# A change to a kernel

A Trainium2 kernel in raw Bass. Each change is traced through the code before it is run; then its result is given, and at the end why.

## The inputs

From the reference program:

~~~python
D_MODEL = 1024
BATCH = 1
SEQ = 512
DEPTH = 1
GDN_HEADS = 8
GDN_DK = 128
GDN_DV = 128
GDN_CONV = 4
CHUNK = 64
SC_WIDTH = D_MODEL
SC_CONV = 3
D_FF_RAW = (8 * D_MODEL + 2) // 3
D_FF = (D_FF_RAW + 255) // 256 * 256
EPS = 1e-6
N_MOD = 6
QK_W = GDN_HEADS * GDN_DK
V_W = GDN_HEADS * GDN_DV
QKV_W = 2 * QK_W + V_W
Q_OFF = 0
K_OFF = Q_OFF + QK_W
V_OFF = K_OFF + QK_W
Z_OFF = V_OFF + V_W
A_OFF = Z_OFF + V_W
BETA_OFF = A_OFF + GDN_HEADS
SCB_OFF = BETA_OFF + GDN_HEADS
SCC_OFF = SCB_OFF + SC_WIDTH
SCX_OFF = SCC_OFF + SC_WIDTH
GA_OFF = SCX_OFF + SC_WIDTH
GB_OFF = GA_OFF + D_MODEL
IN_COLS = GB_OFF + D_MODEL
DEPTH_2 = 2
N_MIXERS = 4
NORM_EPS = 1e-6
ROPE_THETA = 10000.0
HEAD_DIM = 64
NEG_INF = -1e30
POOL_WINDOWS = (2, 4, 8, 16)
POOL_GROUP = D_MODEL // len(POOL_WINDOWS)
DIFF_HEADS = D_MODEL // (2 * HEAD_DIM)
DIFF_SUBLN_EPS = 1e-5
Q_BLOCK = 128
LRU_WIDTH = D_MODEL
LRU_BLOCKS = D_MODEL // HEAD_DIM
LRU_BLOCK_DIM = LRU_WIDTH // LRU_BLOCKS
LRU_CONV = 4
def setup_inputs(seed=0):
    out = dict(first_inputs(seed))
    for name, value in second_inputs(seed + 1).items():
        if name != "x":
            out[name + "_2"] = value
    return out
def setup_inputs(seed=0):
    import zlib
    import numpy as np
    out = dict(_drawn_inputs(seed))
    spreads = {}
    factors = {'norm1_w': 6.455,
     'gdn_norm_w': 64.0,
     'norm2_w': 64.0,
     'diff_lam_q1_2': 4.619,
     'diff_lam_k1_2': 3.298,
     'diff_lam_k2_2': 2.911,
     'ffn_conv_b_2': 4.737,
     'gdn_a_log': 3.138}
    for name, (base, spread) in spreads.items():
        noise = np.random.default_rng([zlib.crc32(name.encode()), seed]).standard_normal(out[name].shape)
        drawn = base * np.exp(spread * noise) if base else spread * noise
        out[name] = jnp.asarray(drawn.astype(out[name].dtype))
    for name, factor in factors.items():
        out[name] = (out[name] * factor).astype(out[name].dtype)
    return out
~~~

## The kernel

This version passes the check below. Parts that the changes do not touch are left out, as marked.

~~~python
from contextlib import ExitStack
import numpy as np
import concourse.bass as bass
from concourse import mybir
F32, F32R, I32 = mybir.dt.float32, mybir.dt.float32r, mybir.dt.int32
ALU = mybir.AluOpType
ACT = mybir.ActivationFunctionType
AX_X = mybir.AxisListType.X
MULT, ADD, SUB = ALU.mult, ALU.add, ALU.subtract
P = 128
T = 512
D = 1024
KD = D // P
NC = T // P
H = 8
FF = 2816
KF = FF // P
UPS = KF // 2
RING = 4
WINDOWS = (2, 4, 8, 16)
BAND = P + WINDOWS[-1]
LEVELS = 6
EPS = 1e-6
SUBLN_EPS = 1e-5
LAM_INIT = 0.8 - 0.6 * float(np.exp(-0.3))
Q0, K0, V0, Z0 = 0, D, 2 * D, 3 * D
AB0 = 4 * D
SCB0 = AB0 + 2 * H
SCC0, SCX0 = SCB0 + D, SCB0 + 2 * D
GA0, GB0 = SCB0 + 3 * D, SCB0 + 4 * D
# ... lines 31 to 33 left out
V_FCW = (256, 384)
# ... lines 35 to 43 left out
S_MS, S_RSTD, S_KSQ, S_KSS, S_KN = 8, 12, 16, 20, 24
# ... lines 45 to 48 left out
S_MAX, S_NEG, S_SUM, S_REC, S_L = 16, 20, 24, 28, 32
W_GAIN, W_CROSS, W_SHIFT, W_SQ = 3, 4, 5, 6
def constants():
# ... lines 52 to 69 left out
    for n in range(NC):
        for g, w in enumerate(WINDOWS):
            first, last = np.maximum(t - w // 2, 0), np.minimum(t + w // 2, T)
# ... lines 73 to 77 left out
def band_span(n, g):
    half = WINDOWS[g] // 2
# ... lines 80 to 84 left out
        self.before = n0 + step * i
# ... lines 86 to 91 left out
    def tile(self, t, i):
        return Tile(self.tile0 + t, self.tiles, i) if self.times > 1 else Tile(self.tile0 + t)
# ... lines 94 to 127 left out
HEAD_FILL.update(kb_rows=2, x_pairs=3, o_turn=2)
# ... lines 129 to 153 left out
def block_kernel(nc, a, out):
    x_kept = nc.dram_tensor("x_kept", (P, KD, T), F32, kind="Internal").ap()
    stream = Stream()
    AB = stream.stage(1, [0])
    QKVZ = stream.stage(4, [1, 7, 6, 0])
    HEAD = stream.stage(8, [0, 1, 0, 7, 1, 0, 6, 1], H - 1)
    LAST = stream.stage(12, [0, 1] * 6)
    GATE = stream.stage(8, [0, 1] * 4, 2)
    WO = stream.stage(4, [5, 6, 0, 1], 2)
    UP = [stream.stage(4, [0, 1, 5, 6], UPS)]
    DOWN = [stream.stage(12, [0, 1] * 2, 2)]
# ... lines 165 to 167 left out
    ATT_Q = stream.stage(3, [5, 6, 0])
# ... lines 169 to 185 left out
    AB_LINKS = 26
    O_BANK = (3, 5, 3, 5)
    Z_BANK = {(0, 0): 4, (1, 0): 7, (2, 0): 5, (3, 0): 6, (0, 1): 0, (1, 1): 1, (2, 1): 4, (3, 1): 7}
    ctx = ExitStack()
    with ctx:
        place = [(nc.sbuf_base + 63) // 64 * 64]
        def sb(name, shape, dt=F32, at=None):
            size = int(np.prod(shape[1:])) * 4
            off = place[0] if at is None else at
            if at is None:
                place[0] += size
            assert off + size <= nc.sbuf_usable_end, (name, off + size, nc.sbuf_usable_end)
            return nc.alloc_sbuf_tensor_at(name, list(shape), dt, offset=off)
# ... lines 199 to 206 left out
        masks = sb("masks", [P, LEVELS, P])
# ... lines 208 to 211 left out
        cact = sb("cact", [P, 2, KD])
# ... lines 213 to 218 left out
        work = place[0] = (place[0] + 63) // 64 * 64
# ... lines 220 to 223 left out
        end = nc.sbuf_usable_end // 64 * 64
# ... lines 225 to 227 left out
        x_tok = sb("x_tok", [P, NC, D], at=wide)
        pack = sb("pack", [P, 4, P], at=wide + 16384)
        ada0 = sb("ada0", [P, KD, 2 * D], at=wide + 18432)
        ada0_sum = sb("ada0_sum", [P, 2 * D], at=wide + 18432 + 65536)
        ab_f = sb("ab_f", [P, T], at=wide)
        ab = [sb(f"ab{n}", [P, NC, 2 * H], at=wide + 2048 + 256 * n) for n in range(7)]
        og_hi = sb("og_hi", [P, H, T], F32R, at=end - 65536)
# ... lines 235 to 248 stand in the diff
        yb = sb("yb", [P, T], at=work + 32768)
        act_hi = sb("act_hi", [P, KF, T], F32R, at=wide)
        act_lo = sb("act_lo", [P, KF, T], F32R, at=wide + 2048 * KF)
        bands = sb("bands", [P, NC, len(WINDOWS), BAND], at=wide)
        z_tok = sb("z_tok", [P, NC, D], at=wide + 9216)
        shift_z = sb("shift_z", [P, D], at=wide + 25600)
        cross, scaled_sq = tmp[:, 0], tmp[:, 1]
        names = ["swap", "rot", "v_f", "o_s", "o_n", "o_sq"]
        at = {n: sb("at_" + n, [P, T], at=wide + 2048 * j) for j, n in enumerate(names)}
        at.update({n: sb("at_" + n, [P, T], at=wide + 4096 * KF + 2048 * j) for j, n in enumerate(("cos", "sin"))})
# ... lines 259 to 261 left out
        at.update({n: sb("at_" + n, [P, T], F32R, at=wide + 2048 * (6 + j)) for j, n in enumerate(split_names)})
# ... lines 263 to 269 left out
        o_tok = sb("o_tok", [P, NC, D], at=h_hi_at)
        ps = ctx.enter_context(nc.psum_tensor("ps", [P, 8, T], F32))
        def bank(b):
            return ps[:, b, :]
# ... lines 274 to 277 left out
        def part(v, n):
            return v[:, P * n:P * n + P]
        def spread(col):
            return col.unsqueeze(2).to_broadcast([P, NC, P])
        def every(tile128):
            return tile128.unsqueeze(1).to_broadcast([P, NC, P])
        def col4(c):
            return small[:, c:c + NC]
        def dyn(buf, m):
            if isinstance(m, int):
                return buf[:, m]
            return buf[:, bass.ds(m, 1), :].rearrange("p o t -> p (o t)")
        def col(buf, c):
            return buf[:, c:c + 1] if isinstance(c, int) else buf[:, bass.ds(c, 1)]
        def head_cols(tok, c):
            if isinstance(c, int):
                return tok[:, :, c]
            return tok[:, :, bass.ds(c, 1)].rearrange("p n o -> p (n o)")
# ... lines 296 to 299 left out
        tile_done = sem("tile_done")
# ... lines 301 to 307 left out
        ada0_own, ab_act, ab_dve, ab_pe = sem("ada0_own"), sem("ab_act"), sem("ab_dve"), sem("ab_pe")
# ... lines 309 to 314 left out
        cv_act, cv_dve, sc_dve = sem("cv_act"), sem("cv_dve"), sem("sc_dve")
        ada_land = [sem("ada_land0"), sem("ada_land1")]
        ada_own = sem("ada_own")
# ... lines 318 to 344 left out
        w_in, w_ada, w_ada_f = rows(a["w_in"][0]), rows(a["w_ada"][0]), rows(a["w_ada_f"])
        w_gdn, w_sc, w_o = rows(a["w_gdn_proj"][0]), rows(a["w_sc_out"][0]), rows(a["w_o"][0])
        w_up = [rows(w) for w in (a["w_ffn_in"][0], a["ffn_w_up_2"][0], a["ffn_w_up_2"][1])]
        w_dn = [rows(w) for w in (a["w_ffn_out"][0], a["ffn_w_down_2"][0], a["ffn_w_down_2"][1])]
        pool_w = a["pool_w_2"][0].rearrange("g (k p) c -> p g k c", p=P)
        w_qkv, w_ao = rows(a["diff_w_qkv_2"][0]), a["diff_w_o_2"][0]
        out_t = out[0].rearrange("(n p) d -> p n d", p=P)
# ... lines 352 to 357 stand in the diff
            def load(tile, src, blocks=KD):
                if tile.n0 >= 2:
                    sp.wait_ge(lo_ready, tile.before - 1)
                sp.dma_start(raw[:, tile.raw, 0:blocks, 0:src.shape[-1]], src).then_inc(w_landed[tile.raw], 16)
            def cols(w, start, k0=0, k=KD):
                return w[:, k0:k0 + k, bass.ds(start, P)]
            sp.dma_start(x_tok[:], a["x"][0].rearrange("(n p) d -> p n d", p=P)).then_inc(x_in, 16)
            for first, src in vectors[9:]:
                sp.dma_start(pack[first % P:first % P + src.shape[0], first // P, :], src).then_inc(pack_in, 16)
            sp.wait_ge(pro_dve, 1)
            load(AB.tile(0, 0), w_in[:, :, AB0:AB0 + 2 * H])
            load(QKVZ.tile(0, 0), cols(w_in, Q0))
            for k in range(KD):
                sp.dma_start(ada0[:, k], w_ada[:, k, 0:2 * D]).then_inc(ada_in[k], 16)
            load(QKVZ.tile(1, 0), cols(w_in, K0))
            load(QKVZ.tile(2, 0), cols(w_in, V0))
            sp.dma_start(masks[:], a["const_masks"]).then_inc(masks_in, 16)
            load(QKVZ.tile(3, 0), cols(w_in, Z0))
# ... lines 376 to 388 stand in the diff
                    load(GATE.tile(2 * m + 1, i), cols(w_gdn, (i + 1) * (4 * P) + (m - 4) * P))
            with sp.Fori(0, 2) as i:
                for m in range(4):
                    load(WO.tile(m, i), cols(w_o, i * (4 * P) + m * P))
            def feed_forward(f):
                with sp.Fori(0, UPS) as i:
                    for j in range(2):
                        load(UP[f].tile(2 * j, i), cols(w_up[f], i * (2 * P) + j * P))
                        load(UP[f].tile(2 * j + 1, i), cols(w_up[f], i * (2 * P) + (FF + j * P)))
                with sp.Fori(0, 2) as i:
                    for m in range(4):
                        for c in range(3):
                            k = min(KD, KF - KD * c)
                            load(DOWN[f].tile(3 * m + c, i), cols(w_dn[f], i * (4 * P) + m * P, KD * c, k), k)
            feed_forward(0)
            for t in range(2):
                tile = POOLW.tile(t, 0)
                sp.wait_ge(lo_ready, tile.before - 1)
                dst = raw[:, tile.raw].rearrange("p (g k e) c -> p (g k) (e c)", g=2, k=2)
                sp.dma_start(dst, pool_w[:, 2 * t:2 * t + 2].rearrange("p g k c -> p (g k) c"))\
                  .then_inc(w_landed[tile.raw], 16)
            sp.wait_ge(tile_done, DOWN[0].tile(9, 1).before + 1)
            sp.dma_start(bands[:], a["const_bands"]).then_inc(bands_in, 16)
            sp.dma_start(pos_i[0:1, :], a["positions_2"].rearrange("(o t) -> o t", o=1)).then_inc(pos_in, 16)
            for n, name in enumerate(("diff_lam_q1_2", "diff_lam_k1_2", "diff_lam_q2_2", "diff_lam_k2_2")):
                sp.dma_start(lam_in[:, n // 2, n % 2], a[name]).then_inc(lam_in_s, 16)
            feed_forward(1)
            for t, which in enumerate((1, 0, 2)):
                load(ATT_Q.tile(t, 0), cols(w_qkv, which * D))
            for h, stage in enumerate([ATT_0] + ATT_H):
                for t, which in enumerate((1, 0, 2)):
                    load(stage.tile(t, 0), cols(w_qkv, (h + 1) * P + which * D))
            for m in range(KD):
                load(ATT_7.tile(m, 0), cols(rows(w_ao), m * P, 0, H - 1), H - 1)
            tile = ATT_WO.tile(0, 0)
            sp.wait_ge(lo_ready, tile.before - 1)
            sp.dma_start(raw[:, tile.raw], w_ao[(H - 1) * P:H * P, :].rearrange("p (m c) -> p m c", c=P))\
              .then_inc(w_landed[tile.raw], 16)
            feed_forward(2)
            for n in range(NC):
                for half, ready in enumerate((fin_dve, fin_act)):
                    cs = slice(T * half, T * half + T)
                    sp.wait_ge(ready, n + 1)
                    sp.dma_start(out_t[:, n, cs], o_tok[:, n, cs]).then_inc(out_done, 16)
            sp.wait_ge(out_done, 16 * KD)
        @block.gpsimd
        def _(pool):
            minus_half = small[:, S_HALF:S_HALF + 1].to_broadcast([P, NC])
            done = {"own": 0, "sum": 0}
            def add_square(m):
                if m == 0:
                    nc.gpsimd.tensor_tensor(sq_sum[:], x[:, m], x[:, m], MULT).then_inc(sq_done, 1)
                else:
                    pool.wait_ge(sq_done, done["sum"])
                    nc.gpsimd.tensor_tensor(sq_tmp[:], x[:, m], x[:, m], MULT).then_inc(sq_own, 1)
                    done["own"] += 1
                    pool.wait_ge(sq_own, done["own"])
                    nc.gpsimd.tensor_tensor(sq_sum[:], sq_sum[:], sq_tmp[:], ADD).then_inc(sq_done, 1)
                done["sum"] += 1
# ... lines 448 to 450 left out
            def sum_seven(stage):
                for m in range(KD - 1):
                    b, before = stage.out(m % 4, m // 4)
                    pool.wait_ge(out_used[b], before + 1)
                    add_square(m)
            pool.wait_ge(pro_dve, 2)
# ... lines 457 to 489 stand in the diff
                    if n >= 2:
                        pool.wait_ge(g_pe, step(PE_STEPS, f"y{n - 2}", h))
# ... lines 492 to 500 stand in the diff
                pool.wait_ge(g_pe, step(PE_STEPS, "ada_turns", h))
            pool.wait_ge(masks_in, 16)
# ... lines 503 to 513 stand in the diff
                nc.gpsimd.dma_start(x[:, ms], x_kept[:, ms]).then_inc(x_back[half], 16)
            pool.wait_ge(mix_lo, KD)
            sum_seven(WO)
            factor(N_FFN)
            sum_seven(DOWN[0])
            factor(N_OUT1)
            pool.wait_ge(pl_mean, 1)
# ... lines 521 to 533 left out
        def _(act):
# ... lines 535 to 546 left out
            def weighted(m):
                b, before = DOWN[0].out(m % 4, m // 4)
                act.wait_ge(out_used[b], before + 1)
                nc.scalar.activation(h_hi[:, m], x[:, m], ACT.Copy, scale=col(wsc[:, W_GAIN], m)).then_inc(pl_hi, 1)
                if m >= 3:
                    act.wait_ge(pl_scaled, m - 2)
                nc.scalar.activation(tmp[:, 2 + m % 2] if m else scaled_sq, x[:, m], ACT.Square,
                                     scale=col(wsc[:, 2], m)).then_inc(pl_sq, 1)
# ... lines 555 to 561 left out
            def unnormed_hi(r, gain, m):
                nc.scalar.activation(h_hi[:, m], x[:, m], ACT.Copy, scale=col(vec, gain + m)).then_inc(n_hi, 1)
# ... lines 564 to 566 left out
            def square(r, m):
                if m >= 6:
                    act.wait_ge(fsq_add, (KD - 2) * DVE_SUMS.index(r) + 1)
                nc.scalar.activation(tmp[:, m % 6], x[:, m], ACT.Square).then_inc(fsq_act, 1)
            def square_last(stage):
                b, before = stage.out(3, 1)
                act.wait_ge(out_used[b], before + 1)
                nc.scalar.activation(tmp[:, 5], x[:, KD - 1], ACT.Square).then_inc(sq_last, 1)
            def final_weighted(m):
# ... lines 576 to 579 left out
                nc.scalar.activation(tmp[:, m % 4], x[:, m], ACT.Copy, scale=col(vec, V_FIN + m)).then_inc(fin_x, 1)
# ... lines 581 to 591 left out
            for first, src in vectors[:9]:
                act.dma_start(pack[first % P:first % P + src.shape[0], first // P, :], src).then_inc(pack_in, 16)
            act.wait_ge(pro_dve, 2)
            act.dma_start(small[0:H, S_DT:S_DT + 1], a["gdn_dt_bias"][0].rearrange("(p o) -> p o", o=1)).then_inc(ab_in, 16)
            act.dma_start(alog[:], a["gdn_a_log"].to_broadcast([P, H])).then_inc(ab_in, 16)
            act.wait_ge(pro_dve, 3)
            nc.scalar.activation(cact[:, 0], vec[:, V_C:V_C + KD], ACT.Tanh, scale=0.5).then_inc(pro_act, 1)
# ... lines 599 to 613 left out
            def decay_exp():
                act.wait_ge(ab_dve, 1)
                nc.scalar.activation(ab[1][:], ab[0][:], ACT.Abs).then_inc(ab_act, 1)
                act.wait_ge(ab_act, 1)
                nc.scalar.activation(ab[1][:], ab[1][:], ACT.Exp, scale=-1.0).then_inc(ab_act, 1)
# ... lines 619 to 625 left out
            def conv_tanh(stage, t, i, n, hh):
                b, before = stage.out(t, i)
                act.wait_ge(out_used[b], before + 1)
                if not (isinstance(hh, int) and hh == 0 and n == 0):
                    act.wait_ge(cv_dve, 10 * hh + 3 * n)
                nc.scalar.activation(gd["th"][:], conv_bufs[n][:], ACT.Tanh, scale=0.5).then_inc(cv_act, 1)
            def z_tile(stage, t, i, hh):
                b, before = stage.out(t, i)
                act.wait_ge(tile_done, stage.tile(t, i).before + 1)
                nc.scalar.activation(gd["z_g"][:], bank(b), ACT.Copy, scale=small[:, S_GNW:S_GNW + 1]).then_inc(cv_act, 1)
                act.wait_ge(cv_dve, 10 * hh + 9)
                nc.scalar.activation(gd["th"][:], bank(b), ACT.Tanh, scale=0.5).then_inc(out_used[b], 1)
# ... lines 638 to 649 left out
            act.wait_ge(ab_dve, AB_LINKS)
# ... lines 651 to 653 left out
            def second_gate(m):
                if m == 0:
                    act.wait_ge(x_saved, 16)
                b, before = next_tile(LAST, 4 + m, 0)
                nc.scalar.activation(gb_t[:, m], bank(b), ACT.Tanh, scale=0.5).then_inc(out_used[b], 1)
            def head(stage, i, h):
                more = stage is HEAD
# ... lines 661 to 666 left out
                def first_gate():
                    b, before = next_tile(stage, 3, i)
                    nc.scalar.activation(dyn(ga_t, h), bank(b), ACT.Tanh, scale=0.5).then_inc(out_used[b], 1)
                after_pe("kv_tokens")
                for n in range(NC):
                    k_sq = nc.scalar.activation(part(gd["y_t"], n), part(bank(2), n), ACT.Square,
# ... lines 673 to 675 left out
                nc.scalar.activation(gd["dec"][:], gd["dec"][:], ACT.Exp).then_inc(g_act, 1)
                nc.scalar.activation(col4(S_EG), head_cols(g_tok, h), ACT.Exp).then_inc(g_act, 1)
                after_dve("g_left")
                nc.scalar.activation(gd["y_t"][:], bank(4), ACT.Exp).then_inc(g_act, 1)
                nc.scalar.activation(col4(S_ELAST), chunks(bank(4))[:, :, P - 1], ACT.Exp).then_inc(g_act, 1)
                nc.scalar.activation(col4(S_ELEFT), col4(S_LEFT), ACT.Exp).then_inc(g_act, 1)
                ahead(0)
                b, before = stage.out(0, i)
                act.wait_ge(tile_done, stage.tile(0, i).before + 1)
                nc.scalar.activation(gd["cc"][:], bank(b), ACT.Copy).then_inc(out_used[b], 1)
# ... lines 686 to 693 stand in the diff
                    after_pe(f"u{n}")
                    nc.scalar.activation(gd["u_t"][:], bank(6), ACT.Copy).then_inc(g_act, 1)
                    if more and n == 0:
                        after_dve("q_g")
                        conv_tap(stage, 1, i, 0, h + 1)
                        ahead(1)
                    if more and n == 1:
# ... lines 701 to 703 left out
                    if more and n == 2:
                        conv_tanh(stage, 2, i, 1, h + 1)
                    if more and n == 3:
                        conv_tap(stage, 3, i, 2, h + 1)
                        ahead(3)
                    if more and n == 4:
                        conv_tanh(stage, 3, i, 2, h + 1)
                    if more and n == LEVELS - 1:
                        ahead(4)
                    if not more and n <= 1:
                        ahead(n + 1)
                    if not more and n == 2:
                        first_gate()
                    if not more and n >= 4:
                        second_gate(n - 4)
                after_pe("w")
                nc.scalar.activation(gd["x_t"][:], bank(7), ACT.Copy).then_inc(g_act, 1)
                if more:
                    ahead(5)
                else:
                    second_gate(2)
# ... lines 725 to 731 stand in the diff
                    b, before = stage.out(6, i)
                    act.wait_ge(tile_done, stage.tile(6, i).before + 1)
                    nc.scalar.activation(dyn(ga_t, h), bank(b), ACT.Tanh, scale=0.5).then_inc(out_used[b], 1)
                else:
                    second_gate(4)
                after_dve("o_gate")
                nc.scalar.activation(dyn(og_hi, h), gd["low_d"][:], ACT.Copy).then_inc(g_act, 1)
                if more:
# ... lines 740 to 744 left out
            with act.Fori(0, H - 1) as h:
                head(HEAD, h, h)
            head(LAST, 0, H - 1)
            act.wait_ge(out_used[LAST.out(2, 0)[0]], LAST.out(2, 0)[1] + 1)
# ... lines 749 to 752 left out
            with act.Fori(0, 2) as i:
# ... lines 754 to 762 left out
            def rope_tables():
# ... lines 764 to 767 left out
                nc.scalar.activation(at["cos"][:], tmp[:, 1], ACT.Sin, bias=small[:, S_PI2:S_PI2 + 1], scale=-1.0)\
                  .then_inc(rp_act, 1)
            def feed_forward(f):
                base = 0 if f == 0 else 2 * UPS + 4 * UPS * (f - 1)
                own = 4 * UPS * (f - 1)
                with act.Fori(0, UPS) as i:
                    for j in range(2):
                        if f == 0:
                            b, before = next_tile(UP[f], 2 * j, i)
                            nc.scalar.activation(tmp[:, j], bank(b), ACT.Tanh, scale=0.5).then_inc(f_act, 1)
                        else:
# ... lines 779 to 781 left out
                            nc.scalar.activation(tmp[:, 2 + j], tmp[:, j], ACT.Identity,
                                                 bias=col(vec, 2 * i + (V_FCB + KF * (f - 1) + j)),
                                                 scale=col(vec, 2 * i + (V_FCW[f - 1] + KF + j))).then_inc(f_act, 1)
                            act.wait_ge(f_dve, 4 * i + (own + 2 * j + 2))
# ... lines 786 to 850 left out
            def att_head(stage, h, nxt):
# ... lines 852 to 854 left out
                def exp(q):
# ... lines 856 to 858 left out
                    for c in range(2):
                        s = 2 * (q % 2) + c
                        e = nc.scalar.activation(prob[:, q % 2, c], bank(2 + s), ACT.Exp, bias=small[:, S_NEG + s:S_NEG + s + 1],
                                                 scale=0.125, accum_out=small[:, S_SUM + s:S_SUM + s + 1])
# ... lines 863 to 889 left out
                nc.scalar.activation(at["o_s"][:], bank(7), ACT.Copy, scale=small[:, S_SUB:S_SUB + 1]).then_inc(t_act, 1)
                nc.scalar.activation(at["o_sq"][:], bank(7), ACT.Square).then_inc(t_act, 1)
# ... lines 892 to 899 left out
                act.wait_ge(t_dve, step(ATT_DVE, "scale", h))
# ... lines 901 to 921 left out
        def _(dve):
# ... lines 923 to 959 left out
            def mean_squares(r):
                dve.wait_ge(n_pe, 2 * r + 1)
                nc.vector.tensor_scalar(col4(S_MS), bank(2)[:, 0:NC], EPS, None, ADD).then_inc(n_dve, 1)
# ... lines 963 to 968 left out
            def normed_shift(r, scale, shift, late=None):
# ... lines 970 to 974 left out
                for m in range(KD):
                    if m >= 4:
                        dve.wait_ge(h_ready, split_base(r) + m - 3)
                    nc.vector.scalar_tensor_tensor(tmp[:, 2 + m % 4], x[:, m], scale(m), bank(3), MULT, MULT).then_inc(n_ht, 1)
# ... lines 979 to 997 left out
            nc.vector.scalar_tensor_tensor(cact[:, 1], cact[:, 0], 1.0, vec[:, V_C:V_C + KD], ADD, MULT).then_inc(pro_dve, 1)
            dve.wait_ge(pro_dve, 4)
            nc.vector.tensor_scalar(cact[:, 1], cact[:, 1], 0.5, None, MULT).then_inc(pro_dve, 1)
# ... lines 1001 to 1006 left out
            for k in range(KD):
                src = ada0[:, k, T:4 * T]
                dve.wait_ge(ada_in[k], 16)
                if k == 0:
                    nc.vector.tensor_scalar(total, src, cact[:, 1, k:k + 1], None, MULT).then_inc(ada0_own, 1)
                else:
                    dve.wait_ge(ada0_own, k)
                    nc.vector.scalar_tensor_tensor(total, src, cact[:, 1, k:k + 1], total, MULT, ADD).then_inc(ada0_own, 1)
                if k == 3:
                    dve.wait_ge(x_sq, 1)
                    nc.vector.tensor_scalar(col4(S_MS), col4(S_SQX), 1.0 / D, EPS, MULT, ADD).then_inc(n_dve, 1)
# ... lines 1018 to 1033 left out
            def link(ins):
                ins.then_inc(ab_dve, 1)
                links[0] += 1
                dve.wait_ge(ab_dve, links[0])
            def conv_taps(stage, t, i, n, hh):
# ... lines 1039 to 1041 left out
                for d in (1, 2, 3):
                    if d > 1:
                        dve.wait_ge(cv_dve, 10 * hh + 3 * n + d - 1)
                    nc.vector.scalar_tensor_tensor(buf[:, d:T], bank(b)[:, 0:T - d],
                                                   col(vec, hh + (V_CONV + 24 * (3 - d) + 8 * n)), buf[:, d:T], MULT, ADD)\
                      .then_inc(*((cv_dve, 1) if d < 3 else (out_used[b], 1)))
            def conv_silu(n, hh):
                dve.wait_ge(cv_act, 7 * hh + 2 * n + 2)
                nc.vector.scalar_tensor_tensor(conv_bufs[n][:], gd["th"][:], 1.0, conv_bufs[n][:], ADD, MULT).then_inc(cv_dve, 1)
            def z_silu(stage, t, i, hh):
# ... lines 1052 to 1054 left out
                nc.vector.scalar_tensor_tensor(gd["z_g"][:], gd["th"][:], 1.0, gd["z_g"][:], ADD, MULT).then_inc(cv_dve, 1)
# ... lines 1056 to 1099 left out
            def head(stage, i, h):
                more = stage is HEAD
# ... lines 1102 to 1104 left out
                def short_conv():
                    b0, before0 = stage.out(0, i)
                    b, before = stage.out(scx, i)
                    dve.wait_ge(cv_dve, 10 * h + (19 if more else 10))
                    dve.wait_ge(out_used[b0], before0 + 1)
                    dve.wait_ge(tile_done, stage.tile(scx, i).before + 1)
                    nc.vector.tensor_tensor(gd["cx"][:], gd["cc"][:], bank(b), MULT).then_inc(out_used[b], 1)
                    dve.wait_ge(out_used[b], before + 1)
                    nc.vector.tensor_scalar(gd["cc"][:], gd["cx"][:], col(vec, h + (V_SCONV + 16)), None, MULT)\
# ... lines 1114 to 1116 left out
                        nc.vector.scalar_tensor_tensor(gd["cc"][:, d:T], gd["cx"][:, 0:T - d],
                                                       col(vec, h + (V_SCONV + 8 * (2 - d))), gd["cc"][:, d:T],
                                                       MULT, ADD).then_inc(sc_dve, 1)
                def short_gate():
# ... lines 1121 to 1123 left out
                    nc.vector.tensor_tensor(dyn(sc_out, h), gd["cc"][:], bank(b), MULT).then_inc(out_used[b], 1)
                def after_pe(name):
                    dve.wait_ge(g_pe, step(PE_STEPS, name, h))
                def after_act(name):
                    dve.wait_ge(g_act, step(ACT_STEPS, name, h))
                def own(name):
# ... lines 1130 to 1132 left out
                nc.vector.tensor_scalar(col4(S_KSS), col4(S_KSQ), 4 * EPS, None, ADD).then_inc(g_dve, 1)
                after_pe("g_rows")
                for n in range(NC):
                    arg = nc.vector.scalar_tensor_tensor(part(gd["dec"], n), part(bank(4), n), col(g_tok[:, n], h),
                                                         cst[:, C_LOW:C_LOW + P], SUB, ALU.min)
# ... lines 1138 to 1144 left out
                nc.vector.tensor_tensor(gd["low_d"][:], gd["dec"][:], bank(7), MULT).then_inc(g_dve, 1)
                own("kb_decay")
                for n in range(NC):
                    low = nc.vector.scalar_tensor_tensor(part(gd["low"], n), part(bank(5), n), small[:, S_KN + n:S_KN + n + 1],
                                                         part(gd["low_d"], n), MULT, MULT)
                low.then_inc(g_dve, 1)
                own("lower")
                nc.vector.tensor_tensor(chunks(gd["u_t"][:]), chunks(gd["low"][:]), every(cst[:, C_L1:C_L1 + P]), MULT)\
                  .then_inc(g_dve, 1)
                own("u_pairs")
                nc.vector.tensor_tensor(chunks(gd["u_t"][:]), chunks(gd["u_t"][:]), every(ident), ADD).then_inc(g_dve, 1)
                after_act("exp_g_rows")
                nc.vector.tensor_tensor(gd["q_g"][:], gd["q_s"][:], gd["y_t"][:], MULT).then_inc(g_dve, 1)
                for n in range(NC):
                    qk = nc.vector.scalar_tensor_tensor(part(gd["qk_t"], n), part(bank(6), n), small[:, S_KN + n:S_KN + n + 1],
                                                        part(gd["dec"], n), MULT, MULT)
                qk.then_inc(g_dve, 1)
                ahead(0)
                for n in range(LEVELS):
                    after_pe(f"y{n}")
                    if n == 0:
                        own("q_g")
                    nc.vector.tensor_tensor(chunks(gd["y_t"][:]), chunks(bank(4)), every(ident), ADD).then_inc(g_dve, 1)
                    if n == 1:
                        after_act("q_squares")
                        nc.vector.tensor_scalar(col4(S_QSQ), col4(S_QSQ), P * EPS * 4 * EPS, None, ADD).then_inc(g_dve, 1)
                    if n == 0:
                        after_act("exp_g")
                        nc.vector.tensor_tensor(col4(S_KBEG), col4(S_KB), col4(S_EG), MULT).then_inc(g_dve, 1)
                        nc.vector.tensor_tensor(chunks(gd["v_b"][:]), chunks(bank(3)), spread(head_cols(bh_tok, h + H)), MULT)\
                          .then_inc(g_dve, 1)
                        own("kbeg_scale")
                        nc.vector.tensor_tensor(chunks(gd["k_beg"][:]), chunks(bank(2)), spread(col4(S_KBEG)), MULT)\
                          .then_inc(g_dve, 1)
                    if more and n == 1:
                        conv_taps(stage, 1, i, 0, h + 1)
                    if more and n == 2:
                        conv_silu(0, h + 1)
                    if more and n == 3:
                        ahead(2)
                    if more and n == 4:
                        conv_taps(stage, 3, i, 2, h + 1)
                    if not more and n == 1:
                        ahead(1)
                    if not more and n == LEVELS - 1:
                        ahead(4)
                    if n == LEVELS - 1:
                        break
                    after_pe(f"x{n}")
                    nc.vector.tensor_copy(gd["x_t"][:], bank(5)).then_inc(g_dve, 1)
                    if n == 0:
                        after_act("exp_left")
                        for c in range(NC):
                            k_dec = nc.vector.scalar_tensor_tensor(part(gd["k_dec"], c), part(bank(2), c), small[:, S_KN + c:S_KN + c + 1],
                                                                   small[:, S_ELEFT + c:S_ELEFT + c + 1].to_broadcast([P, P]), MULT, MULT)
                        k_dec.then_inc(g_dve, 1)
                    if more and n == 1:
                        ahead(1)
                    if more and n == 2:
                        conv_taps(stage, 2, i, 1, h + 1)
                    if more and n == 3:
                        conv_silu(1, h + 1)
# ... lines 1207 to 1212 stand in the diff
                    if not more and n in (2, 3):
                        ahead(n)
                if more:
                    conv_silu(2, h + 1)
                    short_conv()
                for n in range(NC):
                    after_pe(f"v_new{n}")
                    nc.vector.tensor_copy(part(gd["y_t"], n), part(bank(2), n)).then_inc(g_dve, 1)
                    if more and n == 0:
                        ahead(4)
                    if n < NC - 1:
                        after_pe(f"o{n}")
                        if n == 0:
                            nc.vector.tensor_copy(state[:], part(bank(4), 0)).then_inc(g_dve, 1)
                        else:
                            nc.vector.scalar_tensor_tensor(state[:], state[:], small[:, S_ELAST + n:S_ELAST + n + 1],
                                                           part(bank(4), 0), MULT, ADD).then_inc(g_dve, 1)
                    if more and n == 1:
                        short_gate()
                        ahead(5)
                    if not more and n < 3:
                        ahead(5 + n)
                after_act(f"o_squares{NC - 1}")
# ... lines 1236 to 1239 left out
                own("ada_sum")
                nc.vector.tensor_tensor(mod[:, bass.ds(4 * h + 16, 4)], small[:, S_ADA:S_ADA + 4],
                                        vec[:, bass.ds(4 * h + (V_BADA + 16), 4)], ADD).then_inc(g_dve, 1)
                own("ada_f_sum")
                nc.vector.tensor_tensor(mod[:, bass.ds(2 * h + 48, 2)], small[:, S_ADA + 4:S_ADA + 6],
                                        vec[:, bass.ds(2 * h + V_BADAF, 2)], ADD).then_inc(g_dve, 1)
                dve.wait_ge(g_pool, step(POOL_STEPS, "o_norm", h))
                for n in (0, 1):
                    o_n = nc.vector.tensor_tensor(chunks(gd["low"][:])[:, n::2], chunks(bank(O_BANK[n]))[:, n::2],
                                                  spread(col4(S_ON))[:, n::2], MULT)
                o_n.then_inc(g_dve, 1)
                nc.vector.tensor_copy(col4(S_G), head_cols(g_tok, h + 1 if more else h)).then_inc(g_dve, 1)
                if more:
                    ahead(6)
                dve.wait_ge(cv_dve, 10 * h + 10)
                after_pe("o_turn")
                nc.vector.tensor_tensor(gd["low_d"][:], bank(7), gd["z_g"][:], MULT).then_inc(g_dve, 1)
                after_act("o_hi")
                nc.vector.tensor_tensor(dyn(og_lo, h), gd["low_d"][:], dyn(og_hi, h).bitcast(F32), SUB).then_inc(g_dve, 1)
# ... lines 1259 to 1325 left out
            def feed_forward(f):
                base = 0 if f == 0 else 2 * UPS + 4 * UPS * (f - 1)
                own = 4 * UPS * (f - 1)
                with dve.Fori(0, UPS) as i:
                    for j in range(2):
# ... lines 1331 to 1335 left out
                        else:
# ... lines 1337 to 1345 left out
                            dve.wait_ge(f_dve, 4 * i + (own + 2 * j + 1))
# ... lines 1347 to 1430 left out
            own = [0]
            def link(ins):
                ins.then_inc(pl_own, 1)
                own[0] += 1
                dve.wait_ge(pl_own, own[0])
# ... lines 1436 to 1440 left out
            nc.vector.tensor_scalar(ms, ms, 0.0, EPS, ALU.max, ADD).then_inc(pl_mean, 1)
# ... lines 1442 to 1500 left out
            def att_head(stage, h, nxt):
# ... lines 1502 to 1508 left out
                def own(name):
# ... lines 1510 to 1603 left out
        def _(pe):
# ... lines 1605 to 1721 left out
            pe.wait_ge(ab_dve, 17)
# ... lines 1723 to 1726 left out
            def head(stage, i, h, fills):
                q_s, k_s, v_s, x_t, y_t, u_t = [gd[n] for n in ("q_s", "k_s", "v_s", "x_t", "y_t", "u_t")]
# ... lines 1729 to 1736 left out
                def after_act(name):
                    pe.wait_ge(g_act, step(ACT_STEPS, name, h))
# ... lines 1739 to 1746 left out
                pe.wait_ge(cv_dve, 10 * h + 9)
                pe.wait_ge(g_dve, last_head("o_scale", h))
                by_chunk(2, k_s, None, True)
                by_chunk(3, v_s, None, True).then_inc(g_pe, 1)
# ... lines 1751 to 1756 left out
                by_chunk(6, k_s, q_s).then_inc(g_pe, 1)
# ... lines 1758 to 1763 left out
                by_chunk(4, u_t, None, True).then_inc(g_pe, 1)
                by_chunk(7, q_s, None, True).then_inc(g_pe, 1)
                for n in range(LEVELS):
# ... lines 1767 to 1772 left out
                    by_chunk(4, low_part[n % 2], x_t).then_inc(g_pe, 1)
# ... lines 1774 to 1779 left out
                    if n < LEVELS - 1:
                        by_chunk(5, u_t, y_t).then_inc(g_pe, 1)
                    by_chunk(6, y_t, u_t).then_inc(g_pe, 1)
# ... lines 1783 to 1787 left out
                by_chunk(7, gd["k_beg"], u_t).then_inc(g_pe, 1)
                for n in range(NC):
                    fill(f"v_new{n}")
                    v_new = nc.tensor.matmul(part(bank(2), n), part(u_t, n), part(gd["v_b"], n), start=True, stop=n == 0)
# ... lines 1792 to 1801 left out
                        nc.tensor.matmul(part(bank(O_BANK[n]), n), part(gd["q_g"], n), state[:], start=True, stop=False)
                    o = nc.tensor.matmul(part(bank(O_BANK[n]), n), part(gd["qk_t"], n), part(y_t, n), start=n == 0, stop=True)
                    if n < NC - 1:
                        o = nc.tensor.matmul(part(bank(4), 0), part(gd["k_dec"], n), part(y_t, n), start=True, stop=True)
# ... lines 1806 to 1816 left out
                by_chunk(7, gd["low"], None, True).then_inc(g_pe, 1)
# ... lines 1818 to 2022 left out
    arrays.update(const_tile=tile, const_masks=masks, const_bands=bands)
# ... lines 2024 to 2029 left out
~~~

## The check

Each version is built for the chip and then run in the instruction-level simulator with its race detector on. The run must end, and the outputs must be finite and agree with the reference within bounds. A version can fail by a data race, a semaphore race, a deadlock, NaN or inf, wrong values, a read of memory that it has not written, or a refusal by the build. The simulator fills memory that was never written with NaN and refuses most reads of bytes that still belong to an earlier tile. The race detector takes semaphore waits and drains, with what follows from them, as order. Queue order serves between TensorE's matmuls and transposes, except in the row-tile case below; on another engine it does not order a compute instruction's write after an earlier compute instruction's read, whatever the distance. It also counts as data races, when nothing orders them, two engines on one PSUM bank and 32-partition quadrant, reads included; two matmuls from different row tiles of one tiling mode into one bank and quadrant; and two Pool instructions in which different Q7 cores both read or both write the same 16 partitions, the cores being counted from each operand's start partition. A wait on an engine's compute instruction covers its earlier compute instructions. Most reads of SBUF or PSUM bytes last written under another tensor's name are refused, padding included.

## Change 1, to the kernel above

~~~diff
--- before.py
+++ after.py
@@ -235,14 +235,14 @@
         og_lo = sb("og_lo", [P, H, T], F32R, at=end - 49152)
         sc_out = sb("sc_out", [P, KD, T], at=end - 32768)
         ga_t = sb("ga_t", [P, KD, T], at=end - 16384)
-        names = ["q_s", "k_s", "v_s", "z_g", "th", "cc", "dec", "low_d", "low", "qk_t", "q_g", "u_t", "x_t",
-                 "y_t", "k_beg", "k_dec", "v_b", "q_sq", "dia"]
+        names = ["q_s", "k_s", "v_s", "z_g", "th", "cc", "dec", "low_d", "low", "q_g", "u_t", "x_t",
+                 "y_t", "k_beg", "k_dec", "v_b", "dia"]
         gd = {n: sb("gd_" + n, [P, T], at=work + 2048 * j) for j, n in enumerate(names)}
-        gd["cx"] = gd["th"]
+        gd["qk_t"], gd["cx"] = gd["dec"], gd["th"]
         low_part = (gd["low_d"], gd["dia"])
-        ada_w = sb("ada_w", [P, 2, KD // 2, P], at=work + 2048 * len(names))
-        ada_s = sb("ada_s", [P, 6, P], at=work + 2048 * len(names) + 4096)
-        assert work + 2048 * len(names) + 4096 + 3072 <= end - 65536
+        ada_w = sb("ada_w", [P, 2, KD, P], at=work + 2048 * len(names))
+        ada_s = sb("ada_s", [P, 6, P], at=work + 2048 * len(names) + 8192)
+        assert work + 2048 * len(names) + 8192 + 3072 <= end - 65536
         sc_hi = sb("sc_hi", [P, KD, T], F32R, at=work)
         sc_lo = sb("sc_lo", [P, KD, T], F32R, at=work + 16384)
         gb_t = x
@@ -352,6 +352,9 @@
         ROPE_SETUP = 12
         def roped(n):
             return ROPE_SETUP + 3 * n
+        def ada_tile(h, j):
+            return w_ada[:, :, bass.ds(h * (4 * P) + (2 * D + j * P), P)] if j < 4 else \
+                w_ada_f[:, :, bass.ds(h * (2 * P) + (j - 4) * P, P)]
         block = ctx.enter_context(nc.Block())
         @block.sync
         def _(sp):
@@ -376,13 +379,53 @@
             sp.wait_ge(x_even, KD // 2)
             sp.wait_ge(x_odd, KD // 2)
             sp.dma_start(x_kept, x[:]).then_inc(x_saved, 16)
-            with sp.Fori(0, H - 1) as i:
-                for t, c in enumerate((SCC0, Q0 + P, K0 + P, V0 + P, SCX0, SCB0, GA0, Z0 + P)):
-                    load(HEAD.tile(t, i), cols(w_in, i * P + c))
-            for t, c in enumerate((SCC0, SCX0, SCB0, GA0)):
-                load(LAST.tile(t, 0), cols(w_in, (H - 1) * P + c))
-            for m in range(KD):
-                load(LAST.tile(4 + m, 0), cols(w_in, GB0 + m * P))
+            def head_tile(t, i):
+                c = (SCC0, Q0 + P, K0 + P, V0 + P, SCX0, SCB0, GA0, Z0 + P)[t]
+                load(HEAD.tile(t, i), cols(w_in, i * P + c))
+            def last_tile(t):
+                first = (SCC0, SCX0, SCB0, GA0)
+                load(LAST.tile(t, 0), cols(w_in, (H - 1) * P + first[t] if t < 4 else GB0 + (t - 4) * P))
+            def ada_load(h, j, i, done):
+                sp.wait_ge(ada_own, 24 * i + 4 * done + 5)
+                sp.dma_start(ada_w[:, j % 2], ada_tile(h, j)).then_inc(ada_land[j % 2], 16)
+            for t in range(2):
+                head_tile(t, 0)
+            sp.wait_ge(ab_dve, AB_LINKS)
+            for j in range(2):
+                sp.dma_start(ada_w[:, j], ada_tile(0, j)).then_inc(ada_land[j], 16)
+            for t in range(2, 6):
+                head_tile(t, 0)
+            with sp.Fori(0, H - 2) as i:
+                head_tile(6, i)
+                head_tile(7, i)
+                ada_load(i, 2, i, 0)
+                ada_load(i, 3, i, 1)
+                head_tile(0, i + 1)
+                ada_load(i, 4, i, 2)
+                head_tile(1, i + 1)
+                ada_load(i, 5, i, 3)
+                ada_load(i + 1, 0, i, 4)
+                head_tile(2, i + 1)
+                ada_load(i + 1, 1, i, 5)
+                for t in (3, 4, 5):
+                    head_tile(t, i + 1)
+            h = H - 2
+            head_tile(6, h)
+            head_tile(7, h)
+            ada_load(h, 2, h, 0)
+            ada_load(h, 3, h, 1)
+            last_tile(0)
+            ada_load(h, 4, h, 2)
+            last_tile(1)
+            ada_load(h, 5, h, 3)
+            ada_load(h + 1, 0, h, 4)
+            last_tile(2)
+            ada_load(h + 1, 1, h, 5)
+            h = H - 1
+            for t in range(3, 12):
+                last_tile(t)
+                if t >= 7 and t < 11:
+                    ada_load(h, t - 5, h, t - 7)
             with sp.Fori(0, 2) as i:
                 for m in range(4):
                     load(GATE.tile(2 * m, i), cols(w_sc, (i + 1) * (4 * P) + (m - 4) * P))
@@ -457,33 +500,21 @@
             nc.gpsimd.memset(small[:, S_HALF:S_HALF + 1], -0.5).then_inc(pro_pool, 1)
             pool.wait_ge(pro_pool, 1)
             factor(N_MIX)
-            def ada_load(h, j, half):
-                ks = slice(4 * half, 4 * half + 4)
-                src = w_ada[:, ks, bass.ds(h * (4 * P) + (2 * D + j * P), P)] if j < 4 else \
-                    w_ada_f[:, ks, bass.ds(h * (2 * P) + (j - 4) * P, P)]
-                nc.gpsimd.dma_start(ada_w[:, half], src).then_inc(ada_land[half], 16)
-            def head(h, more):
-                own = [42 * h + 1]
+            def head(h):
+                own = [24 * h + 1]
                 def add(dst, a, b, op=ADD):
                     nc.gpsimd.tensor_tensor(dst, a, b, op).then_inc(ada_own, 1)
                     own[0] += 1
                     pool.wait_ge(ada_own, own[0])
-                def modulation(j, half):
-                    w = ada_w[:, half]
-                    pool.wait_ge(ada_land[half], 96 * h + 16 * (j + 1))
-                    add(w, w, cact[:, 1, 4 * half:4 * half + 4].unsqueeze(2).to_broadcast([P, 4, P]), MULT)
+                def modulation(j):
+                    w = ada_w[:, j % 2]
+                    pool.wait_ge(ada_land[j % 2], 48 * h + 16 * (j // 2 + 1))
+                    add(w, w, cact[:, 1, :].unsqueeze(2).to_broadcast([P, KD, P]), MULT)
+                    add(w[:, 0:4], w[:, 0:4], w[:, 4:8])
                     add(w[:, 0:2], w[:, 0:2], w[:, 2:4])
-                    add(w[:, 0] if half else ada_s[:, j], w[:, 0], w[:, 1])
-                    if half:
-                        add(ada_s[:, j], ada_s[:, j], w[:, 0])
-                    if j < 5:
-                        ada_load(h, j + 1, half)
-                    elif more:
-                        ada_load(h + 1, 0, half)
-                modulation(0, 0)
+                    add(ada_s[:, j], w[:, 0], w[:, 1])
                 pool.wait_ge(g_dve, step(DVE_STEPS, "kss", h))
                 nc.gpsimd.tensor_tensor(col4(S_KN), col4(S_KSS), minus_half, ALU.pow).then_inc(g_pool, 1)
-                modulation(0, 1)
                 pool.wait_ge(g_pe, heads(PE_STEPS, h))
                 pool.wait_ge(g_dve, step(DVE_STEPS, "lower", h))
                 for n in range(LEVELS):
@@ -492,9 +523,8 @@
                     nc.gpsimd.tensor_tensor(chunks(low_part[n % 2][:]), chunks(gd["low"][:]), every(masks[:, n]), MULT)\
                       .then_inc(g_pool, 1)
                     if n >= 1:
-                        modulation((n + 1) // 2, (n + 1) % 2)
-                for n in range(LEVELS + 1, 12):
-                    modulation(n // 2, n % 2)
+                        modulation(n - 1)
+                modulation(LEVELS - 1)
                 pool.sem_inc(g_pool, 1)
                 pool.wait_ge(g_dve, step(DVE_STEPS, "o_mean", h))
                 nc.gpsimd.tensor_tensor(col4(S_ON), col4(S_OMS), minus_half, ALU.pow).then_inc(g_pool, 1)
@@ -503,11 +533,8 @@
             pool.wait_ge(ab_dve, AB_LINKS)
             pool.sem_inc(g_pool, 1)
             pool.sem_inc(ada_own, 1)
-            for half in range(2):
-                ada_load(0, 0, half)
-            with pool.Fori(0, H - 1) as h:
-                head(h, True)
-            head(H - 1, False)
+            with pool.Fori(0, H) as h:
+                head(h)
             for half in range(2):
                 ms = slice(4 * half, 4 * half + 4)
                 pool.wait_ge(mixed, 4 * half + 4)
@@ -686,8 +713,9 @@
                 after_pe("x_pairs")
                 nc.scalar.activation(gd["x_t"][:], bank(4), ACT.Copy).then_inc(g_act, 1)
                 after_pe("q_tokens")
+                act.wait_ge(cv_dve, 10 * h + 10)
                 for n in range(NC):
-                    q_sq = nc.scalar.activation(part(gd["q_sq"], n), part(bank(7), n), ACT.Square, scale=(P * EPS) ** 0.5,
+                    q_sq = nc.scalar.activation(part(gd["th"], n), part(bank(7), n), ACT.Square, scale=(P * EPS) ** 0.5,
                                                 accum_out=small[:, S_QSQ + n:S_QSQ + n + 1])
                 q_sq.then_inc(g_act, 1)
                 for n in range(LEVELS):
@@ -725,7 +753,7 @@
                     second_gate(3)
                 for n in range(NC):
                     after_pe(f"o{n}")
-                    nc.scalar.activation(part(gd["q_sq"], n), part(bank(O_BANK[n]), n), ACT.Square,
+                    nc.scalar.activation(part(gd["dia"], n), part(bank(O_BANK[n]), n), ACT.Square,
                                          accum_out=small[:, S_OSQ + n:S_OSQ + n + 1]).then_inc(g_act, 1)
                 if more:
                     ahead(6)
@@ -1207,6 +1235,7 @@
                     if more and n == 4:
                         ahead(3)
                     if not more and n == 0:
+                        after_act("q_squares")
                         short_conv()
                     if not more and n == 1:
                         short_gate()
~~~

### Trace

1. The hunks in order.
 - Buffers: `qk_t` and `q_sq` leave `names` (19 to 17). `qk_t` aliases `dec`. `ada_w` becomes [P, 2, 8, P], and `ada_s` sits behind it.
 - `ada_tile` is new, shared by SP.
 - SP: the HEAD and LAST loads are re-ordered, with `ada_load` between them, waiting on `ada_own` and raising `ada_land`.
 - Pool: its DMAs go. `modulation(j)` takes four adds, 24 per head, and one `Fori(0, H)` runs all heads.
 - ACT: the q squares write `th` after a `cv_dve` wait. The o squares write `dia`.
 - DVE: `after_act("q_squares")` precedes LAST's `short_conv`.

2. Space. Old: 19*2048 + 4096 + 3072 = 46080. New: 17*2048 + 8192 + 3072 = 46080. The assert sees the same number, and `ada_s` stays at work+43008. `ada_w` grows downwards to work+34816. `yb` ends at 32768+2048 = work+34816, and `sc_lo` ends at work+32768, so neither overlaps `ada_w`.

3. Does `dec` survive as `qk_t`? `dec` is read for `low_d`, then `own("kb_decay")` waits for that DVE instruction. The qk loop reads `part(gd["dec"], n)` and writes the same elements. The printed readers of `dec` as decay all come earlier. PE reads it as `qk_t` in the o matmuls. Head h+1 rewrites `dec` after `after_pe("g_rows")`, a later PE step that covers those matmuls. Both keys are one tensor, so the name rule is met.

4. Can the o squares in `dia` collide? Pool writes `dia` at levels 1, 3 and 5, and PE reads it in y1, y3 and y5. ACT writes after `after_pe(f"o{n}")`, later on PE than y5. Next head, Pool waits for DVE's "lower", which follows DVE's `after_act` on `o_squares3`. Both directions have a chain of waits.

5. `th` before the q squares. Its earlier reader is `z_silu` of head h. Each conv has two counted taps plus one silu: 3*3 = 9, and `z_silu` makes 10. The new `act.wait_ge(cv_dve, 10 * h + 10)` therefore covers it. Could this wait hang? DVE's own `conv_taps` at level 1 expects counts above 10(h+1), and LAST's `short_conv` waits for 10h+10 on DVE's own count, so `z_silu(h)` comes before those points. Its call site is left out, but nothing printed makes it depend on head h's q squares.

6. `th` after the q squares. In HEAD, DVE passes `after_act("q_squares")` at level 1 before `conv_taps(stage, 1, i, 0, h + 1)`. `conv_tanh` waits for `out_used` from those taps, so it is ordered. HEAD's `short_conv`, which writes `cx`, comes later still on DVE. In LAST, `short_conv` runs at n == 0, before that level-1 wait. The added `after_act` is what orders it. It cannot hang on x_pairs: x0 follows y0, which needs `x_t` copied by ACT; q_tokens precedes y0 on PE.

7. Pool counts. `ada_own` starts at 1. Head 0: modulation 0 ends at 5, modulation 1 at 9, modulation 5 at 25 = 24*1+1. SP's `24*i + 4*done + 5` gives 5 for done 0, exactly when modulation 0 has finished with buffer 0. In head 3, done 4 waits for 93 = 73+20. In head 7, done 3 waits for 185 = 169+16. Each overwrite of `ada_w[:, j % 2]` waits for that buffer's last read.

8. Landing counts. Each buffer gets three loads a head, 48. Head 0, j=4 on buffer 0: 48. Head 1, j=0: 64. Head 7, j=5 on buffer 1: 336+48 = 384 = 24 loads. Two loads on one semaphore are never in flight together, because the next is issued only after the modulation that waited for the previous. The Trainium skill's DMA page warns about sharing a semaphore between in-flight transfers; that does not arise here.

9. Arithmetic. The product is [P, 8, P] against `cact[:, 1, :]` broadcast; then 8 to 4 to 2 to 1, with disjoint second operands and a wait after every add. The operands are SBUF, legal for Pool. `ada_s` is protected by Pool's wait for "ada_turns" before the next head.

10. Loop coverage. HEAD tiles 0..5 of head 0 come first. `Fori(0, 6)` loads 6, 7 of i and 0..5 of i+1. Then tiles 6, 7 of head 6 and LAST 0..11 follow. The stream order is unchanged. Ada pieces run 0..5 for every head, the last head's j=2..5 coming at t=7..10.

11. First ada loads. The old Pool waited for `ab_dve >= AB_LINKS`; SP now waits for the same count. HEAD tiles 0 and 1 are issued ahead of it. ACT's printed `act.wait_ge(ab_dve, AB_LINKS)` precedes the heads. Whether DVE needs HEAD tile 2 split before its last link lies in lines left out; nothing printed suggests so.

12. Can the new coupling of weights and ada loads hang? A load of tile n waits for `lo_ready >= n-1`, so tile n-2 must be split. HEAD's ada j=2 stands behind tile 7, hence behind tile 5's split. Pool needs that ada data for modulation 2 at level 3, after emitting mask 3. DVE can thus reach y3 but not y4 while Pool waits. Which `ahead` splits tile 5 is in a left-out body. With `RING = 4` a lead of three tiles would make it `ahead(2)`, at y3: reachable. A lead of two would make it `ahead(3)`, after x4: a cycle. The printed lines do not decide the lead.

13. The rest under a lead of three. HEAD's ada j=4 stands behind tile 0 of i+1, so behind tile 6's split at `ahead(3)` after x4; mask 4 precedes modulation 3, whose data is issued earlier, and mask 5 precedes modulation 4. j=5 needs tile 7's split at `ahead(4)`, v_new0; Pool has then emitted all masks. LAST: j=2 needs tile 5 split, at `ahead(2)` after x2; j=3 `ahead(3)` after x3; j=4 `ahead(4)` at y5; j=5 `ahead(5)` at v_new0. Each comes before the level that Pool would hold up. The placing of the ada loads fits this schedule.

14. Weighing. Counts, aliases and WAR orders close on printed lines. The riskiest new memory access is the q squares in `th`, closed by the `cv_dve` wait and LAST's added `after_act("q_squares")`. The remaining risk is a deadlock through SP's in-order queue if the split lead is shorter than three. The forecast is a pass, with deadlock next.

Verdict before the run: it passes the check (chance of passing: 75 in 100).

### Result

The version passed the check. It also gave the right result on a Trainium2 chip.

## Why change 1 passed

A near version failed with a data race:

~~~text
RaceCondition: Single-core race (core 0)
WRITE(gd_th_91) without proper synchronization with prior op WRITE(gd_th_91) which is Activation instruction #371, but this WRITE is only synchronized with Activation instructions through #370.
Prior Instruction I-1699 : ACT Activation wait:S[cv_dve]>=80 out=[dt.float32@gd_th_91_set:[[512, 128], [1, 128]], dt.float32@small_62_set+84:[[96, 128], [1, 1]]] in=[dt.float32@ps_set+3584:[[4096, 128], [1, 128]], 0, 0.01131370849898476, 0] func=ActivationFunctionType.Square 
[cut]
~~~

From that version to this one:

~~~diff
--- before.py
+++ after.py
@@ -1236,4 +1236,5 @@
                         ahead(3)
                     if not more and n == 0:
+                        after_act("q_squares")
                         short_conv()
                     if not more and n == 1:
~~~

The riskiest edit puts ACT's q squares into `gd["th"]`, which is also `gd["cx"]`, the buffer that `short_conv` writes on DVE. Against the earlier reader, `act.wait_ge(cv_dve, 10 * h + 10)` holds ACT until `z_silu` of that head. The other direction differs by stage.

In HEAD, DVE passes `after_act("q_squares")` at level 1, before the new taps and `short_conv`. In LAST, `short_conv` runs at n == 0, before that wait, so only the added `after_act("q_squares")` orders it.

The near version lacks exactly this line. Its message names a Square with `cv_dve` >= 80, which is 10 * 7 + 10, so h = 7, reading ps+3584, bank 7 (7 * 512): the first q square of LAST. The later write is cut off; it is likely the `gd["cx"]` product. DVE had been ordered only through ACT #370, likely the `x_t` copy that y0, and so x0, depends on; the square is #371, with nothing ordering it.

The race rule comes from the message. That engines run independently and need a semaphore comes from the skill page on the architecture. The counts of `ada_own` (24 per head) and `ada_land` (48) also close.

The trace in hindsight. The forecast was right. Step 6 decided it: it named the added wait as what orders LAST's `short_conv` at n == 0, and the near run shows just that race. Step 1's "Pool: its DMAs go" is too broad: the `ada_load` DMAs go, while `nc.gpsimd.dma_start(x[:, ms], x_kept[:, ms])` remains. Step 1's "re-ordered" is also wrong: the HEAD and LAST loads keep their order, as step 10 says, and the ada loads, with their waits, come between them. Recounted and sound: 46080 bytes both ways, 5, 93 and 185 for `ada_own`, 48, 64 and 384 for `ada_land`. Steps 11, 12 and 13 rested on left-out lines: the lead of three tiles was a guess. The pass settles that no deadlock occurs in SP's queue; it does not show the lead itself.

To carry over. When a scratch output is moved into a buffer that another engine also writes under a second name, check each stage variant separately for a wait, direct or through a chain of waits, that covers the scratch writer (on it or on a later compute instruction of its engine), or for a drain of that engine after it, with what follows from the drain. A chain that reaches only the instruction before it on that engine leaves the write unordered.
